# A change to a kernel

A Trainium2 kernel in raw Bass for eight cores. Each change is traced through the code before it is run; then its result is given, and at the end why.

## The inputs

From the reference program:

~~~python
D_MODEL = 1024
BATCH = 8
SEQ = 2048
DEPTH = 1
DEC_BATCH = 32
DEC_SEQ = 16
S5_GROUP = 16
S5_GROUPS = 32
S5_WIDTH = S5_GROUP * S5_GROUPS
S5_STATE = 64
LRU_WIDTH = D_MODEL
LRU_HEADS = 16
LRU_HEAD_DIM = LRU_WIDTH // LRU_HEADS
LRU_C = 8.0
CONV_W = 4
IN_COLS = 2 * S5_WIDTH + 2 * LRU_WIDTH + 2 * D_MODEL
EPS = 1e-6
DT_MIN = 1e-3
DT_MAX = 1e-1
def setup_inputs(seed: int = 0) -> dict:
    key = jax.random.key(seed)
    ks = jax.random.split(key, 32)
    f = jnp.float32
    nrm = lambda k, s, sc: sc * jax.random.normal(k, s, f)
    x_prompt = nrm(ks[0], (BATCH, SEQ, D_MODEL), 1.0)
    x_sample = nrm(ks[1], (DEC_BATCH, DEC_SEQ, D_MODEL), 1.0)
    state_s5 = nrm(ks[2], (DEPTH, DEC_BATCH, S5_GROUPS, S5_STATE, 2), 0.3)
    state_lru = nrm(ks[3], (DEPTH, DEC_BATCH, LRU_WIDTH), 0.5)
    state_conv = nrm(ks[4], (DEPTH, DEC_BATCH, CONV_W - 1, LRU_WIDTH), 1.0)
    ln_gain = 1.0 + nrm(ks[5], (DEPTH, D_MODEL), 0.05)
    w_in = nrm(ks[6], (DEPTH, D_MODEL, IN_COLS), D_MODEL ** -0.5)
    s5_lambda_re = -0.5 * jnp.exp(nrm(ks[7], (DEPTH, S5_GROUPS, S5_STATE), 0.05))
    s5_lambda_im = (math.pi * jnp.arange(S5_STATE, dtype=f)[None, None, :]
                    + nrm(ks[8], (DEPTH, S5_GROUPS, S5_STATE), 0.02))
    s5_log_dt = jax.random.uniform(ks[9], (DEPTH, S5_GROUPS), f,
                                   math.log(DT_MIN), math.log(DT_MAX))
    s5_b_re = nrm(ks[10], (DEPTH, S5_GROUPS, S5_STATE, S5_GROUP), (2.0 * S5_GROUP) ** -0.5)
    s5_b_im = nrm(ks[11], (DEPTH, S5_GROUPS, S5_STATE, S5_GROUP), (2.0 * S5_GROUP) ** -0.5)
    s5_c_re = nrm(ks[12], (DEPTH, S5_GROUPS, S5_GROUP, S5_STATE), S5_STATE ** -0.5)
    s5_c_im = nrm(ks[13], (DEPTH, S5_GROUPS, S5_GROUP, S5_STATE), S5_STATE ** -0.5)
    s5_d = nrm(ks[14], (DEPTH, S5_GROUPS, S5_GROUP), 1.0)
    w_glu = nrm(ks[15], (DEPTH, S5_WIDTH, S5_WIDTH), S5_WIDTH ** -0.5)
    b_glu = nrm(ks[16], (DEPTH, S5_WIDTH), 0.01)
    conv_w = nrm(ks[17], (DEPTH, CONV_W, LRU_WIDTH), CONV_W ** -0.5)
    conv_b = nrm(ks[18], (DEPTH, LRU_WIDTH), 0.01)
    lru_wa = nrm(ks[19], (DEPTH, LRU_HEADS, LRU_HEAD_DIM, LRU_HEAD_DIM), LRU_HEAD_DIM ** -0.5)
    lru_ba = nrm(ks[20], (DEPTH, LRU_HEADS, LRU_HEAD_DIM), 0.01)
    lru_wx = nrm(ks[21], (DEPTH, LRU_HEADS, LRU_HEAD_DIM, LRU_HEAD_DIM), LRU_HEAD_DIM ** -0.5)
    lru_bx = nrm(ks[22], (DEPTH, LRU_HEADS, LRU_HEAD_DIM), 0.01)
    a_c = jax.random.uniform(ks[23], (DEPTH, LRU_WIDTH), f, 0.9, 0.999)
    a_base = a_c ** (1.0 / LRU_C)
    lru_lambda = jnp.log(a_base) - jnp.log1p(-a_base)
    w_pa = nrm(ks[24], (DEPTH, S5_WIDTH, D_MODEL), S5_WIDTH ** -0.5)
    w_pb = nrm(ks[25], (DEPTH, LRU_WIDTH, D_MODEL), LRU_WIDTH ** -0.5)
    w_out = nrm(ks[26], (DEPTH, D_MODEL, D_MODEL), D_MODEL ** -0.5)
    final_gain = 1.0 + nrm(ks[27], (D_MODEL,), 0.05)
    return {'x_prompt': x_prompt, 'x_sample': x_sample, 'state_s5': state_s5,
            'state_lru': state_lru, 'state_conv': state_conv, 'ln_gain': ln_gain,
            'w_in': w_in, 's5_lambda_re': s5_lambda_re, 's5_lambda_im': s5_lambda_im,
            's5_log_dt': s5_log_dt, 's5_b_re': s5_b_re, 's5_b_im': s5_b_im,
            's5_c_re': s5_c_re, 's5_c_im': s5_c_im, 's5_d': s5_d, 'w_glu': w_glu,
            'b_glu': b_glu, 'conv_w': conv_w, 'conv_b': conv_b, 'lru_wa': lru_wa,
            'lru_ba': lru_ba, 'lru_wx': lru_wx, 'lru_bx': lru_bx, 'lru_lambda': lru_lambda,
            'w_pa': w_pa, 'w_pb': w_pb, 'w_out': w_out, 'final_gain': final_gain}
~~~

## The kernel

This version passes the check below. Parts that the changes do not touch are left out, as marked.

~~~python
import numpy as np
import concourse.bass as bass
import concourse.mybir as mybir
from concourse.bass_utils import run_bass_kernel_spmd
F32 = mybir.dt.float32
BF16 = mybir.dt.bfloat16
I32 = mybir.dt.int32
AF = mybir.ActivationFunctionType
ALU = mybir.AluOpType
NCORES = 8
D = 1024
NTOK = 2048 + 64
NT, HB, NU = 704, 352, 3
NC = NT // 8
NPC = 80
NBLK, NPAIR = 17, 9
RING = 8
NXR = 12
PAD, GB = 4, 358
NG = 2 * NT + 2 * GB
NCP = NC
TWO_PI = float(2 * np.pi)
KZ, KC, K1, K8, NK = 0, 8, 8, 15, 16
FV_CW, FV_CB, FV_BA, FV_BX, FV_LAM, FV_BG, FV_LNG, NFV = 0, 32, 40, 48, 56, 64, 68, 76
class Arena:
    def __init__(self, ap, off=0):
        self.ap = ap
        self.off = off
    def take(self, shape, dt=F32):
        n = int(np.prod(shape[1:]))
        words = (n + 1) // 2 if dt == BF16 else n
        assert self.off + words <= self.ap.shape[1], (self.off, words, self.ap.shape)
        v = self.ap[:, self.off:self.off + words]
        self.off += words
        if dt != F32:
            v = v.bitcast(dt)
        if len(shape) == 3:
            v = v.rearrange("p (a b) -> p a b", b=shape[2])
        elif len(shape) == 4:
            v = v.rearrange("p (a b c) -> p a b c", b=shape[2], c=shape[3])
        return v
class Chain:
    def __init__(self, eng, sem):
        self.eng, self.sem, self.n, self.prior = eng, sem, 0, None
    def ready(self):
        if self.prior is not None:
            self.eng.wait_ge(*self.prior)
        return self.eng
    def put(self, ins, sem=None):
        if sem is None:
            self.n += 1
            ins.then_inc(self.sem, 1)
            self.prior = (self.sem, self.n)
        else:
            ins.then_inc(sem, 1)
            self.prior = (sem, 1)
ZBS = 13
ZCS = (0, 1, 1, 1, 1, 2, 2, 3, 0)
GLU_Z = {(0, 2): (0, 0), (1, 2): (1, 0)}
GLU_REC = {1: (0, 1), 2: (1, 1), 3: (0, 2), 4: (1, 2)}
def zb_at(stage, a, b):
    for n in range(a, b):
        yield stage, n // 3, n % 3
def zcs_of(j):
    a = ZBS + sum(ZCS[:j])
    return zb_at("zc", a, a + ZCS[j])
def glu_of(j):
    if j in GLU_REC:
        yield ("glu",) + GLU_REC[j]
# ... lines 70 to 197 left out
FRONT = ("norm", "ua", "za", "zb", "ub", "merge", "out")
COLS = {"ua": 0, "za": 4, "ub": 8, "zb": 16, "ga": 24, "gb": 32, "pa": 40, "pb": 48}
# ... lines 200 to 217 left out
def build_program():
    nc = bass.Bass("TRN2", target_bir_lowering=False)
    def din(name, shape, dt=F32):
        return nc.dram_tensor(name, list(shape), dt, kind="ExternalInput").ap()
    def dout(name, shape, dt=F32):
        return nc.dram_tensor(name, list(shape), dt, kind="ExternalOutput").ap()
    def dmid(name, shape, dt):
        return nc.dram_tensor(name, list(shape), dt, kind="Internal").ap()
    def sb(name, shape, dt=F32):
        return nc.alloc_sbuf_tensor(name, list(shape), dt).ap()
    def sem(name):
        return nc.alloc_semaphore(name)
# ... lines 230 to 257 left out
    ybz_w = sb("ybz_w", [128, 8448])
    gz_w = sb("gz_w", [128, 4224])
    ring = [sb(f"ring{i}", [128, 1024], BF16) for i in range(RING)]
    wab_w = sb("wab_w", [128, 1024])
# ... lines 262 to 274 left out
    R = sb("R", [128, 24512])
    slot = [nc.alloc_psum_tensor(f"slot{i}", [128, 1024], F32).ap() for i in range(4)]
    szb = ybz_w.bitcast(BF16).rearrange("p (j t) -> p j t", j=8)
    sza = gz_w.bitcast(BF16).rearrange("p (j t) -> p j t", j=4)
    wa_bd = wab_w[:, 0:512].bitcast(BF16).rearrange("p (a b) -> p a b", b=128)
    wx_bd = wab_w[:, 512:1024].bitcast(BF16).rearrange("p (a b) -> p a b", b=128)
    w_glu = glu_w.bitcast(BF16).rearrange("p (a b) -> p a b", b=512)
    A = Arena(R)
# ... lines 283 to 292 left out
    BcT = A.take([128, 16, 2, 128], BF16)
    Cc2 = A.take([128, 16, 2, 128], BF16)
    sga = [R[:, off:off + 1056].bitcast(BF16) for off in [4224 + 1056 * k for k in range(4)] + [1056 * k for k in range(4)]]
    A = Arena(R, T_off)
# ... lines 297 to 299 left out
    A = Arena(R, T_off)
    ma = [A.take([128, NT]) for _ in range(2)]
    mb = [A.take([128, NT]) for _ in range(2)]
    sgb = [A.take([128, NT], BF16) for _ in range(2)]
    mT = A.take([128, 8, NTOK], BF16)
    xr = [A.take([128, D]) for _ in range(3)]
    fg = A.take([128, D])
    xr += [glu_w, wab_w] + [R[:, 1056 * k:1056 * k + D] for k in range(3)] + [gz_w[:, D * k:D * k + D] for k in range(4)]
    w_out = R[:, 4224:4224 + 4096].bitcast(BF16).rearrange("p (a b) -> p a b", b=1024)
    junkB = ybz_w[:, 0:512].bitcast(BF16)
    xt = [R[:, 2816 + 1024 * i:2816 + 1024 * i + 1024] for i in range(4)]
    ln = wab_w
    b2 = glu_w[:, 0:512].rearrange("p (r a b) -> p r a b", r=2, b=16)
    c2 = glu_w[:, 512:1024].rearrange("p (r a b) -> p r a b", r=2, b=16)
    Gz = [ybz_w[:, 2048 * r:2048 * r + 2048].rearrange("p (a b c) -> p a b c", a=16, b=8) for r in range(2)]
    A = Arena(ybz_w, 4224)
    junk = [A.take([128, D], BF16) for _ in range(2)]
    TA, TB = (A.take([128, 8, 8, 16]) for _ in range(2))
    dmask = A.take([128, 512])
    Kv = TA.rearrange("p a b c -> p (a b c)")[:, 0:256].bitcast(BF16)
    A = Arena(R[:, T_off:T_end])
    PWre, PWim = (A.take([128, 16, NK]) for _ in range(2))
    Bre, Bim = (A.take([128, 16, 16]) for _ in range(2))
    xsb = [A.take([128, D], BF16) for _ in range(8)]
    A = Arena(R[:, K_off:])
    KA, KG, MAG = (A.take([128, 16, NK]) for _ in range(3))
    pNI = A.take([128, 16, NK], I32)
    pNF, pHS, PC, PS_, FRK = (A.take([128, 16, NK]) for _ in range(5))
    tb = A.take([128, 16, 16])
    CHT = A.take([128, 16, NC])
    cNI, FRC, cHS = CS.bitcast(I32), CC, CC
    A = Arena(small)
    prm = A.take([128, 3, 16])
    kvec = A.take([128, NK])
    cvec = A.take([128, NC])
    dt_, are, angt, nr, t1, t2, den, cre, cim, FRK8 = (A.take([128, 16]) for _ in range(10))
    yv, av, xv, zv, z2, pv = (A.take([128, 8]) for _ in range(6))
    lam_re, lam_im, logdt = prm[:, 0, :], prm[:, 1, :], prm[:, 2, :]
    ncim = sb("ncim", [128, 16, 16])
    tmpR, tmpI = small[:, 0:40].rearrange("p (a b) -> p a b", b=5), small[:, 40:80].rearrange("p (a b) -> p a b", b=5)
    front, side, wl = tables()
    place = {key: n for n, key in enumerate(wl)}
    def bc_last(ap2, n):
        return ap2.unsqueeze(2).broadcast_to([128, ap2.shape[1], n])
    def bc_mid(ap2, n):
        return ap2.unsqueeze(1).broadcast_to([128, n, ap2.shape[1]])
    def grp(ap4, two, gi):
        return ap4[two * 64:two * 64 + 64, gi, :, :].rearrange("p a b -> p (a b)")
    def rows_of(b):
        return min(128, NTOK - 128 * b), 128 * b
    def fs(key):
        return slot[front[key] % 2]
    def ss(key):
        return slot[2 + side[key] % 2]
    def halves(ps):
        return ps.rearrange("p (b x) -> p b x", b=2)[:, :, 0:HB]
    def two(ap):
        return ap.rearrange("p (b x) -> p b x", b=2)
    def unit(ap, u):
        return ap[:, NT * u:NT * u + NT]
    def wide(u):
        return HB if u < 2 else GB
    def tap_in(key, u, w):
        return fs(key).rearrange("p (b x) -> p b x", b=2)[:, :, 1 + w:1 + w + wide(u)]
    def sample_v(key):
        return fs(key)[:, 798:874].rearrange("p (s l) -> p s l", l=19)
    def part(ap, u):
        return ap[:, NT * u:NT * u + 2 * wide(u)]
    def gaps(ap):
        return ap[:, 2048:NG].rearrange("p (s l) -> p s l", l=19)
    def gated(key, u):
        return ss(key).rearrange("p (b x) -> p b x", b=2)[:, :, 0:wide(u)]
    s_fvl = sem("fvl")
    s_par, s_ln, s_small, s_mid = (sem(n) for n in ("par", "lnl", "smalls", "mid"))
    s_glw, s_wab = sem("glw"), sem("wab")
    s_vs, s_dt, s_ka, s_mag, s_fr, s_hs, s_ch, s_hs2, s_av, s_xv, s_r8 = (
        sem(n) for n in ("vs", "dt", "ka", "mag", "fr", "hs", "ch", "hs2", "avd", "xvd", "r8d"))
    s_pw, s_gz, s_bce, s_c2, s_nc, s_kv, s_te = (
        sem(n) for n in ("pw", "gz", "bce", "c2d", "ncd", "kvd", "te"))
    s_id = sem("idl")
    s_xl = [sem(f"xl{i}") for i in range(4)]
    s_sq, s_sd, s_rcp, s_xb, s_hT, s_pad = (sem(n) for n in ("sq", "sd", "rcp", "xb", "hTd", "pad"))
    s_f, s_s = sem("f"), sem("s")
    s_wd = [sem(f"wd{i}") for i in range(RING)]
    s_ua, s_za, s_zb, s_ga = (sem(n) for n in ("uad", "zad", "zbd", "gad"))
    s_du = [sem(f"du{u}") for u in range(NU)]
    s_u8 = [sem(f"u8{u}") for u in range(NU)]
    s_dy = [sem(f"dy{u}") for u in range(NU)]
    s_ya = [sem(f"ya{u}") for u in range(NU)]
    s_zd, s_z1, s_v, s_spf, s_sp, s_ge, s_gsg, s_gtm, s_yg = (
        sem(n) for n in ("zd", "z1", "v", "spf", "spd", "ge", "gsgd", "gtmd", "yg"))
    s_ub, s_hp, s_cv, s_xcb, s_r, s_i, s_a2, s_a, s_q, s_g1, s_gg, s_gap, s_scan, s_yb, s_hst = (
        sem(n) for n in ("ubd", "hp", "cv", "xcbd", "r", "i", "a2d", "a", "q", "g1", "ggd", "gapd", "scan", "ybd", "hstd"))
    s_tgb, s_ma, s_mb, s_mT, s_wo, s_fg = (sem(n) for n in ("tgb", "mad", "mbd", "mTd", "wo", "fgd"))
    s_xr = [sem(f"xr{i}") for i in range(NXR)]
    s_yst = [sem(f"yst{i}") for i in range(NXR)]
    s_ra, s_sqB, s_sdB, s_rcB, s_fin, s_out = (sem(n) for n in ("ra", "sqB", "sdB", "rcB", "fin", "outs"))
    fdone, sdone = [], []
    for stage, k, u in plan():
# ... lines 399 to 435 left out
        def xrload(b):
            n, r0 = rows_of(b)
            e.dma_start(out=xr[b % NXR][0:n, :], in_=x_all[r0:r0 + n, :]).then_inc(s_xr[b % NXR], 16)
        def xload(b):
            n, r0 = rows_of(b)
            if b >= 4:
                e.wait_ge(s_xb, b - 3)
            e.dma_start(out=xt[b % 4][0:n, :], in_=x_all[r0:r0 + n, :]).then_inc(s_xl[b % 4], 16)
# ... lines 444 to 493 left out
    def pe(e):
        def bank_ab(key):
            f = front[key]
            if f >= 2:
                e.wait_ge(*fdone[f - 2])
            return fs(key)
        def bank_cd(key):
            s = side[key]
            if s >= 2:
                e.wait_ge(*sdone[s - 2])
            return ss(key)
        def chunk(name, k, u):
            n = place[name, k]
            if u == 0:
                e.wait_ge(s_wd[n % RING], 16 * (n // RING + 1))
            return ring[n % RING].rearrange("p (a b) -> p a b", b=128)
        def win(name, k, u, out):
            w = chunk(name, k, u)
            t0 = PAD + NT * u
            for h in range(2):
                for kk in range(8):
                    m = e.matmul(out[:, 512 * h:512 * h + HB], lhsT=w[:, kk, :], rhs=hT[:, kk, t0:t0 + HB], start=kk == 0, stop=kk == 7)
                t0 += HB
            return m
        e.wait_ge(s_id, 16)
        e.wait_ge(s_pad, 3)
        for stage, k, u in plan():
# ... lines 521 to 560 left out
            elif stage == "kv":
                psv = bank_cd((stage, k, u, 0)).rearrange("p (w x) -> p w x", w=2)
                e.wait_ge(s_nc, 1)
                for gp in range(16):
                    for w in range(2):
# ... lines 566 to 592 left out
            elif stage == "y":
                if u == 0:
                    e.wait_ge(s_te, 8)
                    e.wait_ge(s_c2, 4)
                e.wait_ge(s_sp, 2 * u + k + 1)
                for q in range(2):
                    psv = bank_cd((stage, k, u, q)).rearrange("p (b x) -> p b x", b=2)[:, :, 0:HB].rearrange("p b (g c) -> p b g c", g=4)
                    i = 2 * k + q
                    for term in range(3):
                        for gl in range(4):
                            for w in range(2):
                                g = 8 * i + 2 * gl + w
                                gp, h = 4 * i + gl, slice(64 * w, 64 * w + 64)
                                if term == 0:
                                    m = e.matmul(psv[:, w, gl, :], lhsT=Toep[:, 16 * w + gp, :], rhs=U8[u][:, g % 8, g // 8, :], start=gl == 0, stop=False)
                                else:
                                    m = e.matmul(psv[:, w, gl, :], lhsT=Cc2[h, gp, term - 1, :], rhs=Sp[k][term - 1][h, 4 * q + gl, :], start=False, stop=term == 2 and gl == 3)
                    m.then_inc(s_s, 1)
            elif stage == "glu":
# ... lines 612 to 622 left out
            elif stage in ("gr", "gi"):
                if n3 == 0:
                    e.wait_ge(s_wab, 32)
                e.wait_ge(s_xcb, n3 + 1)
                w = wa_bd if stage == "gr" else wx_bd
                out = bank_cd((stage, k, u, 0))
                for h in range(2):
# ... lines 630 to 665 left out
    def act(e):
        e.dma_start(out=prm, in_=s5prm_h).then_inc(s_par, 16)
        e.dma_start(out=kvec, in_=kvec_h).then_inc(s_par, 16)
        e.dma_start(out=fvec, in_=fvec_h).then_inc(s_fvl, 16)
        e.dma_start(out=b2, in_=s5b_h).then_inc(s_small, 16)
        e.dma_start(out=c2, in_=s5c_h).then_inc(s_small, 16)
        def squares(p):
            for b in range(2 * p, min(2 * p + 2, NBLK)):
                m, _ = rows_of(b)
                e.wait_ge(s_xl[b % 4], 16 * (b // 4 + 1))
                if b >= 2:
                    e.wait_ge(s_sq, b - 1)
                e.activation(out=junk[b % 2][0:m, :], in_=xt[b % 4][0:m, :], func=AF.Square, accum_out=statA[0:m, b % 4, 0:1]).then_inc(s_sq, 1)
        def roots(p):
            m, _ = rows_of(2 * p)
            st = statA[0:m, 2 * p % 4:2 * p % 4 + min(2, NBLK - 2 * p), :]
            e.wait_ge(s_sq, min(2 * p + 2, NBLK))
            e.activation(out=st[:, :, 1], in_=st[:, :, 0], func=AF.Sqrt, bias=1e-6, scale=1.0 / D).then_inc(s_sd, 1)
        e.wait_ge(s_par, 32)
        e.activation(out=dt_, in_=logdt, func=AF.Exp).then_inc(s_dt, 1)
        e.wait_ge(s_ka, 1)
        e.activation(out=MAG, in_=KA, func=AF.Exp).then_inc(s_mag, 1)
        e.wait_ge(s_av, 1)
        e.activation(out=xv, in_=av, func=AF.Exp, scale=-1.0).then_inc(s_xv, 1)
        squares(0)
        e.wait_ge(s_fr, 1)
        e.activation(out=PS_, in_=FRK, func=AF.Sin, scale=TWO_PI).then_inc(s_hs, 1)
        e.activation(out=pHS, in_=FRK, func=AF.Sin, scale=TWO_PI / 2).then_inc(s_hs, 1)
        roots(0)
        squares(1)
        roots(1)
        for stage, k, u in plan("act"):
            key = (stage, k, u)
            n = 3 * k + u
            if stage in ("ua", "za", "zb", "ub", "merge"):
                e.wait_ge(s_f, front[key] + 1)
            if stage == "norm":
                e.wait_ge(s_f, front[key] + 1)
                r0 = PAD + 256 * k
                psv = fs(key).bitcast(BF16).rearrange("p (b k t) -> p b k t", b=2, t=128)
                if k < NPAIR - 1:
                    e.copy(out=hT[:, :, r0:r0 + 256].rearrange("p k (b t) -> p b k t", b=2), in_=psv).then_inc(s_hT, 1)
                else:
                    e.copy(out=hT[:, :, r0:r0 + 64], in_=psv[:, 0, :, 0:64]).then_inc(s_hT, 1)
                if k + 2 < NPAIR:
                    squares(k + 2)
                    roots(k + 2)
                if k == 8:
                    e.wait_ge(s_ch, 1)
                    e.activation(out=CS, in_=FRC, func=AF.Sin, scale=TWO_PI).then_inc(s_hs2, 1)
                    e.wait_ge(s_hs2, 1)
                    e.activation(out=cHS, in_=FRC, func=AF.Sin, scale=TWO_PI / 2).then_inc(s_hs2, 1)
                    e.wait_ge(s_hs2, 2)
                    e.activation(out=cHS, in_=cHS, func=AF.Square).then_inc(s_hs2, 1)
                    e.wait_ge(s_hs2, 3)
                    e.activation(out=CC, in_=cHS, func=AF.Identity, scale=-2.0, bias=1.0).then_inc(s_hs2, 1)
                    e.wait_ge(s_r8, 1)
                    e.copy(out=R8T[:, :, 1:NC], in_=bc_last(R8, NC - 1)).then_inc(s_hs2, 1)
                    e.wait_ge(s_small, 32)
                    e.activation(out=ncim, in_=c2[:, 1, :, :], func=AF.Identity, scale=-1.0).then_inc(s_nc, 1)
            elif stage == "ua":
                if u == 2:
                    e.wait_ge(s_xb, NBLK)
                e.copy(out=ua[u][:, :, k, :].rearrange("p t (b c) -> p b t c", b=2),
                       in_=halves(fs(key)).rearrange("p b (c t) -> p b t c", t=8)).then_inc(s_ua, 1)
            elif stage == "za":
                e.activation(out=unit(sza[:, k, :], u).rearrange("p (t b c) -> p b t c", t=8, b=2),
                             in_=halves(fs(key)).rearrange("p b (c t) -> p b t c", t=8), func=AF.Silu).then_inc(s_za, 1)
            elif stage == "zb":
                if n == 0:
                    e.wait_ge(s_s, side["kv", 0, 0, 0] + 1)
                elif n == 12:
                    e.wait_ge(s_s, side["toep", 3, 0, 0] + 1)
                e.activation(out=two(unit(szb[:, k, :], u)), in_=halves(fs(key)), func=AF.Silu).then_inc(s_zb, 1)
            elif stage == "zc":
                e.wait_ge(s_s, side[stage, k, u, 0] + 1)
                e.activation(out=two(unit(szb[:, k, :], u)), in_=halves(ss((stage, k, u, 0))), func=AF.Silu).then_inc(s_zb, 1)
            elif stage == "bct":
                if k == 0:
                    e.wait_ge(s_ch, 1)
                e.wait_ge(s_s, side[stage, k, u, 0] + 1)
                e.copy(out=BcT[:, 4 * k:4 * k + 4, :, :].rearrange("p a r x -> p (a r x)"), in_=ss((stage, k, u, 0))).then_inc(s_bce, 1)
            elif stage == "toep":
                e.wait_ge(s_s, side[stage, k, u, 0] + 1)
                for h in range(2):
                    t = 2 * k + h
                    e.copy(out=Toep[:, :, 16 * t:16 * t + 16], in_=ss((stage, k, u, 0))[:, 512 * h:512 * h + 512].rearrange("p (g x) -> p g x", x=16)).then_inc(s_te, 1)
            elif stage == "y":
                for q in range(2):
                    e.wait_ge(s_s, side[stage, k, u, q] + 1)
                    psv = ss((stage, k, u, q)).rearrange("p (b x) -> p b x", b=2)[:, :, 0:HB].rearrange("p b (g c) -> p b g c", g=4)
                    e.activation(out=U8[u][:, :, 2 * k + q, :].rearrange("p (g w) c -> p w g c", w=2), in_=psv, func=AF.Gelu_apprx_tanh).then_inc(s_ge, 1)
            elif stage == "glu":
                for q in range(2):
                    b = 24 + 2 * k + q
                    e.wait_ge(s_s, side[stage, k, u, q] + 1)
                    g = halves(ss((stage, k, u, q)))
                    e.activation(out=g, in_=g, func=AF.Tanh, bias=hv[:, b:b + 1], scale=0.5).then_inc(s_gsg, 1)
            elif stage == "ub":
                s = k % 2
# ... lines 766 to 769 left out
                if u == 2:
                    e.copy(out=sample_v(key)[:, :, 0:3], in_=halo[:, k, 1:5, :]).then_inc(s_hp, 1)
                    e.wait_ge(s_hp, k + 1)
                m = e.activation(out=part(xc[s], u).rearrange("p (b x) -> p b x", b=2), in_=tap_in(key, u, 3), func=AF.Identity,
                                 scale=fvec[:, FV_CW + 4 * k + 3:FV_CW + 4 * k + 4], bias=fvec[:, FV_CB + k:FV_CB + k + 1])
                if u == 2:
                    e.copy(out=halo[:, k, 0, :], in_=fs(key)[:, 795:798])
                    m = e.copy(out=halo[:, k, 1:5, :], in_=sample_v(key)[:, :, 16:19])
                m.then_inc(s_ub, 1)
            elif stage in ("gr", "gi"):
# ... lines 780 to 782 left out
                if u == 0 and k >= 2:
                    e.wait_ge(s_yb, k - 1)
                    e.wait_ge(s_hst, k - 1)
                dst, b, done = (rb[s], k, s_r) if stage == "gr" else (ig[s], 8 + k, s_i)
                e.wait_ge(s_s, side[stage, k, u, 0] + 1)
                e.activation(out=part(dst, u).rearrange("p (b x) -> p b x", b=2), in_=gated((stage, k, u, 0), u), func=AF.Tanh, bias=hv[:, b:b + 1], scale=0.5).then_inc(done, 1)
            elif stage == "exp":
                e.wait_ge(s_r, 3 * k + 3)
                if k >= 1:
                    e.wait_ge(s_gg, k)
                e.activation(out=a2, in_=rb[k % 2], func=AF.Exp, scale=clam[:, k:k + 1], bias=clam[:, k:k + 1]).then_inc(s_a2, 1)
            elif stage == "sqrt":
                e.wait_ge(s_a2, k + 1)
                for v in range(NU if k == 7 else 1):
                    o = part(a2, v) if k == 7 else a2
                    e.activation(out=o, in_=o, func=AF.Sqrt, bias=0.25, scale=-0.25).then_inc(s_q, 1)
            elif stage == "decay":
                e.wait_ge(s_a2, k + 1)
                e.activation(out=rb[k % 2], in_=rb[k % 2], func=AF.Exp, scale=hv[:, 16 + k:17 + k], bias=hv[:, 16 + k:17 + k]).then_inc(s_a, 1)
            elif stage == "ga":
                if n == 0:
# ... lines 804 to 808 left out
                e.wait_ge(s_s, side[stage, k, u, 0] + 1)
                e.activation(out=two(unit(sga[k], u)), in_=halves(ss((stage, k, u, 0))), func=AF.Tanh, scale=0.5).then_inc(s_ga, 1)
            elif stage == "merge":
                if n == 0:
                    e.wait_ge(s_yb, 7)
                    e.wait_ge(s_hst, 7)
                if n >= 2:
                    e.wait_ge(s_mb, n - 1)
                e.activation(out=two(sgb[n % 2]), in_=halves(fs(key)), func=AF.Tanh, scale=0.5).then_inc(s_tgb, 1)
            elif stage == "out":
                m, _ = rows_of(k)
# ... lines 820 to 823 left out
                else:
                    e.wait_ge(s_sqB, k)
                e.activation(out=junkB[0:m, :], in_=xr[k % NXR][0:m, :], func=AF.Square, accum_out=st[:, 0:1]).then_inc(s_sqB, 1)
                e.wait_ge(s_sqB, k + 1)
                e.activation(out=st[:, 1:2], in_=st[:, 0:1], func=AF.Sqrt, bias=1e-6, scale=1.0 / D).then_inc(s_sdB, 1)
    def dve(e):
        c = Chain(e, s_vs)
        def tt(out, a, b, op, to=None):
            c.put(c.ready().tensor_tensor(out=out, in0=a, in1=b, op=op), to)
        def ts(out, a, s1, op0, s2=None, op1=None):
            if op1 is None:
                c.put(c.ready().tensor_scalar(out=out, in0=a, scalar1=s1, scalar2=None, op0=op0))
            else:
                c.put(c.ready().tensor_scalar(out=out, in0=a, scalar1=s1, scalar2=s2, op0=op0, op1=op1))
        def cp(out, a):
            c.put(c.ready().tensor_copy(out=out, in_=a))
        def norm(b):
            n, _ = rows_of(b)
            p = b // 2
            if b == 0:
                e.wait_ge(s_ln, 16)
            if b % 2 == 0:
                pair = statA[0:n, b % 4:b % 4 + min(2, NBLK - b), :]
                e.wait_ge(s_sd, p + 1)
                e.reciprocal(out=pair[:, :, 2], in_=pair[:, :, 1]).then_inc(s_rcp, 1)
                e.wait_ge(s_rcp, p + 1)
            if b >= 8:
                e.wait_ge(s_f, front["norm", p - 4, (p - 4) // 3] + 1)
            e.scalar_tensor_tensor(out=xsb[b % 8][0:n, :], in0=xt[b % 4][0:n, :], scalar=statA[0:n, b % 4, 2:3], in1=ln[0:n, :], op0=ALU.mult, op1=ALU.mult).then_inc(s_xb, 1)
        def family(half, k0, Xre, Xim):
            G = slice(8 * half, 8 * half + 8)
            def pw(p):
                return p[:, G, k0:k0 + 8].unsqueeze(3).broadcast_to([128, 8, 8, 16])
            def bb(x):
                return x[:, G, :].unsqueeze(2).broadcast_to([128, 8, 8, 16])
            tt(TA, pw(PWre), bb(Xre), ALU.mult)
            tt(TB, pw(PWim), bb(Xim), ALU.mult)
            yield G
            tt(TA, pw(PWre), bb(Xim), ALU.mult)
            tt(TB, pw(PWim), bb(Xre), ALU.mult)
            yield G
        def glu(k, u):
            yz = sza[:, :, NT * u:NT * u + NT]
            if k == 0:
                e.wait_ge(s_ya[u], 128)
                e.wait_ge(s_za, 4 * u + 4)
                e.tensor_tensor(out=yz.rearrange("p i (t c) -> p i t c", t=8), in0=ua[u].rearrange("p t i c -> p i t c"),
                                in1=yz.rearrange("p i (t c) -> p i t c", t=8), op=ALU.mult).then_inc(s_gtm, 1)
            e.wait_ge(s_gtm, u + 1)
            for q in range(2):
                e.wait_ge(s_gsg, 4 * u + 2 * k + q + 1)
                o = two(yz[:, 2 * k + q, :])
                e.scalar_tensor_tensor(out=o, in0=halves(ss(("glu", k, u, q))), scalar=1.0, in1=o, op0=ALU.add, op1=ALU.mult).then_inc(s_yg, 1)
        def finish(v):
            I, B = part(ig[1], v), part(rb[1], v)
# ... lines 879 to 886 left out
            if v == 2:
                e.tensor_copy(out=gaps(ig[1])[:, :, 2], in_=hst[:, 7, 1:5])
                e.memset(gaps(rb[1])[:, :, 2], 0.0).then_inc(s_gap, 1)
                e.wait_ge(s_gap, 8)
            first = hst[:, 7, 0:1] if v == 0 else rb[1][:, NT * v - 1:NT * v]
            if v > 0:
                e.wait_ge(s_scan, 7 + v)
# ... lines 894 to 898 left out
            if v == 2:
                Y = szb[:, 7, 2048:NTOK].rearrange("p (s l) -> p s l", l=16)
                m = e.tensor_tensor(out=Y, in0=gaps(rb[1])[:, :, 3:19], in1=Y, op=ALU.mult)
            m.then_inc(s_yb, 1)
        flat = lambda ap: ap.rearrange("p a b c -> p a (b c)")
        e.memset(hT[:, :, 0:PAD], 0.0).then_inc(s_pad, 1)
        e.memset(identp[:, 128:240], 0.0).then_inc(s_pad, 1)
# ... lines 906 to 909 left out
        ts(angt, angt, 1.0 / TWO_PI, ALU.mult)
        tt(KA, bc_last(are, NK), bc_mid(kvec, 16), ALU.mult, to=s_ka)
        lamv = fvec[:, FV_LAM:FV_LAM + 8]
        e.wait_ge(s_fvl, 16)
        ts(yv, lamv, -1.0, ALU.mult)
        tt(av, yv, lamv, ALU.max, to=s_av)
        tt(KG, bc_last(angt, NK), bc_mid(kvec, 16), ALU.mult)
        cp(pNI, KG)
        cp(pNF, pNI)
        tt(FRK, KG, pNF, ALU.subtract, to=s_fr)
        cp(FRK8, FRK[:, :, K8])
        tt(nr, lam_re, lam_re, ALU.mult)
        tt(t2, lam_im, lam_im, ALU.mult)
        tt(den, nr, t2, ALU.add)
        c.put(c.ready().reciprocal(out=den, in_=den))
        e.wait_ge(s_xv, 1)
        ts(zv, xv, 2.0, ALU.add)
        c.put(c.ready().reciprocal(out=zv, in_=zv))
        tt(zv, zv, xv, ALU.mult)
        tt(z2, zv, zv, ALU.mult)
        ts(pv, z2, 1.0 / 11, ALU.mult, 1.0 / 9, ALU.add)
        for cst in (1.0 / 7, 1.0 / 5, 1.0 / 3, 1.0):
            tt(pv, pv, z2, ALU.mult)
            ts(pv, pv, cst, ALU.add)
        tt(pv, pv, zv, ALU.mult)
        ts(yv, yv, 0.0, ALU.max)
        c.put(c.ready().scalar_tensor_tensor(out=pv, in0=pv, scalar=2.0, in1=yv, op0=ALU.mult, op1=ALU.add))
        ts(clam, pv, -8.0, ALU.mult)
        ts(hv[:, 0:8], fvec[:, FV_BA:FV_BA + 8], 0.5, ALU.mult)
        ts(hv[:, 8:16], fvec[:, FV_BX:FV_BX + 8], 0.5, ALU.mult)
        ts(hv[:, 16:24], clam, 0.5, ALU.mult)
        ts(hv[:, 24:28], fvec[:, FV_BG:FV_BG + 4], 0.5, ALU.mult)
        norm(0)
        e.wait_ge(s_mag, 1)
        c.put(c.ready().tensor_copy(out=R8, in_=MAG[:, :, K8]), s_r8)
        e.wait_ge(s_hs, 2)
        tt(PWim, MAG, PS_, ALU.mult)
        tt(pHS, pHS, pHS, ALU.mult)
        ts(PC, pHS, -2.0, ALU.mult, 1.0, ALU.add)
        tt(PWre, MAG, PC, ALU.mult)
        norm(1)
        lbim = PWim[:, :, K1]
        ts(nr, PWre[:, :, K1], -1.0, ALU.add)
        tt(t1, nr, lam_re, ALU.mult)
        tt(t2, lbim, lam_im, ALU.mult)
        tt(t1, t1, t2, ALU.add)
        norm(2)
        tt(cre, t1, den, ALU.mult)
        tt(t1, lbim, lam_re, ALU.mult)
        tt(t2, nr, lam_im, ALU.mult)
        tt(t1, t1, t2, ALU.subtract)
        tt(cim, t1, den, ALU.mult)
        norm(3)
        e.wait_ge(s_small, 32)
        bre, bim = b2[:, 0, :, :], b2[:, 1, :, :]
        tt(Bre, bc_last(cre, 16), bre, ALU.mult)
        tt(tb, bc_last(cim, 16), bim, ALU.mult)
        tt(Bre, Bre, tb, ALU.subtract)
        norm(4)
        tt(Bim, bc_last(cre, 16), bim, ALU.mult)
# ... lines 970 to 973 left out
        tt(CHT, bc_last(FRK8, NC), bc_mid(cvec, 16), ALU.mult)
        norm(6)
        cp(cNI, CHT)
        cp(FRC, cNI)
        norm(7)
        tt(FRC, CHT, FRC, ALU.subtract, to=s_ch)
        for half in range(2):
            norm(8 + 4 * half)
            for r, G in enumerate(family(half, KZ, Bre, Bim)):
                m = c.ready().tensor_tensor(out=flat(Gz[r][:, G]), in0=flat(TA), in1=flat(TB), op=ALU.add if r else ALU.subtract)
                if r:
                    m.then_inc(s_gz, 1)
                    c.prior = (s_gz, half + 1)
                else:
                    c.put(m)
                norm(9 + 4 * half + r)
            norm(11 + 4 * half)
        norm(16)
        for half in range(2):
            for r, G in enumerate(family(half, KC, c2[:, 0, :, :], c2[:, 1, :, :])):
                o = Cc2[:, G, r, :]
                if r == 0:
                    m = c.ready().tensor_tensor(out=o, in0=flat(TA), in1=flat(TB), op=ALU.subtract)
                else:
                    m = c.ready().scalar_tensor_tensor(out=o, in0=flat(TA), scalar=-1.0, in1=flat(TB), op0=ALU.mult, op1=ALU.subtract)
                m.then_inc(s_c2, 1)
                c.prior = (s_c2, 2 * half + r + 1)
        c.ready()
        e.wait_ge(s_hs2, 5)
        for stage, k, u in plan():
            key = (stage, k, u)
            n = 3 * k + u
            if stage == "kv":
                e.wait_ge(s_s, side["kv", 0, 0, 0] + 1)
                e.wait_ge(s_mid, 96)
                for w in range(2):
                    psv = ss(("kv", 0, 0, 0)).rearrange("p (w x) -> p w x", w=2)[:, w, 0:256]
                    e.tensor_tensor(out=Kv[:, 256 * w:256 * w + 256], in0=psv, in1=dmask[:, 256 * w:256 * w + 256], op=ALU.add).then_inc(s_kv, 1)
            elif stage == "z":
                v = 2 * u + k
                G = slice(8 * k, 8 * k + 8)
                cc, cs, r8 = CC[:, G, :], CS[:, G, :], R8T[:, G, :]
                fl = lambda ap: ap.rearrange("p a c -> p (a c)")
                if v > 0:
                    e.wait_ge(s_sp, v)
                if v == 0:
                    e.wait_ge(s_f, front["norm", 8, 2] + 1)
                if v == 4:
                    for tab in (CC, CS):
                        e.tensor_copy(out=tab[:, :, 80:88].rearrange("p a (s c) -> p a s c", c=2), in_=tab[:, :, 0:2].unsqueeze(2).broadcast_to([128, 16, 4, 2])).then_inc(s_vs, 1)
                    e.memset(R8T[:, :, 80:88:2], 0.0).then_inc(s_vs, 1)
                    e.wait_ge(s_vs, c.n + 3)
                nf = 1 if u < 2 else 5
                for q in range(2):
                    sl = slice(4 * q, 4 * q + 4)
                    psv = ss((stage, k, u, q)).rearrange("p (b x) -> p b x", b=2)[:, :, 0:HB].rearrange("p b (g r c) -> p b g r c", g=2, r=2)
                    four = lambda ap: ap[:, sl, :].rearrange("p (b g) c -> p b g c", b=2)
                    e.wait_ge(s_s, side[stage, k, u, q] + 1)
                    e.tensor_tensor(out=four(ZR), in0=psv[:, :, :, 0, :], in1=four(cc), op=ALU.mult)
                    e.tensor_tensor(out=four(S1), in0=psv[:, :, :, 1, :], in1=four(cs), op=ALU.mult)
                    e.tensor_tensor(out=four(ZI), in0=psv[:, :, :, 1, :], in1=four(cc), op=ALU.mult)
                    e.tensor_tensor(out=four(S2), in0=psv[:, :, :, 0, :], in1=four(cs), op=ALU.mult).then_inc(s_zd, 1)
                r8b = R8[:, G].unsqueeze(2).broadcast_to([128, 8, nf])
                e.tensor_tensor(out=tmpR[:, :, 0:nf], in0=s5st[:, 0, G, 0:nf], in1=r8b, op=ALU.mult)
                e.tensor_tensor(out=tmpI[:, :, 0:nf], in0=s5st[:, 1, G, 0:nf], in1=r8b, op=ALU.mult).then_inc(s_v, 1)
                e.wait_ge(s_zd, 2 * v + 2)
                e.tensor_tensor(out=ZR, in0=ZR, in1=S1, op=ALU.add)
                e.tensor_tensor(out=ZI, in0=ZI, in1=S2, op=ALU.subtract).then_inc(s_z1, 1)
                e.wait_ge(s_v, 5 * v + 1)
                e.wait_ge(s_z1, v + 1)
# ... lines 1044 to 1052 left out
                e.tensor_tensor(out=S2, in0=WI, in1=cs, op=ALU.mult)
                e.tensor_tensor(out=S1, in0=WR, in1=cc, op=ALU.mult)
                e.tensor_tensor(out=ZI, in0=WR, in1=cs, op=ALU.mult)
                e.tensor_tensor(out=ZR, in0=WI, in1=cc, op=ALU.mult).then_inc(s_v, 1)
                e.wait_ge(s_v, 5 * v + 5)
                if (k, u) in GLU_Z:
                    glu(*GLU_Z[k, u])
                if v > 1:
                    e.wait_ge(s_s, side["y", k, u - 1, 1] + 1)
                e.tensor_tensor(out=Sp[k][0][:, :, 1:NC], in0=S1[:, :, 0:NC - 1], in1=S2[:, :, 0:NC - 1], op=ALU.subtract).then_inc(s_vs, 1)
                e.tensor_tensor(out=Sp[k][1][:, :, 1:NC], in0=ZR[:, :, 0:NC - 1], in1=ZI[:, :, 0:NC - 1], op=ALU.add).then_inc(s_vs, 1)
                c.n += 2 if v != 4 else 5
                e.wait_ge(s_vs, c.n)
                for r in range(2):
# ... lines 1067 to 1070 left out
                e.wait_ge(s_spf, v + 1)
                last = slice(NC - 1, NC) if u < 2 else slice(NPC - 1, NPC)
                e.tensor_tensor(out=s5st[:, 0, G, 0:1], in0=S1[:, :, last], in1=S2[:, :, last], op=ALU.subtract)
                m = e.tensor_tensor(out=s5st[:, 1, G, 0:1], in0=ZR[:, :, last], in1=ZI[:, :, last], op=ALU.add)
                if u == 2:
                    e.tensor_tensor(out=s5st[:, 0, G, 1:5], in0=S1[:, :, 81:88:2], in1=S2[:, :, 81:88:2], op=ALU.subtract)
                    m = e.tensor_tensor(out=s5st[:, 1, G, 1:5], in0=ZR[:, :, 81:88:2], in1=ZI[:, :, 81:88:2], op=ALU.add)
                m.then_inc(s_sp, 1)
            elif stage == "rec" and k == 8:
                finish(u)
            elif stage == "rec":
# ... lines 1082 to 1084 left out
                def tap(v, w):
                    if w == 0:
                        e.wait_ge(s_ub, 3 * k + v + 1)
                    else:
                        e.wait_ge(s_cv, 9 * k + 3 * v + w)
                    o = part(xc[sn], v).rearrange("p (b x) -> p b x", b=2)
                    e.scalar_tensor_tensor(out=o, in0=tap_in(("ub", k, v), v, w), scalar=cw[w], in1=o, op0=ALU.mult, op1=ALU.add).then_inc(s_cv, 1)
                def cast(v):
                    m = 3 * k + v
                    if m == 0:
                        e.wait_ge(s_s, side["y", 1, 2, 1] + 1)
                    if m >= 2:
                        was = (m - 2) // 3, (m - 2) % 3, 0
                        e.wait_ge(s_s, max(side[("gr",) + was], side[("gi",) + was]) + 1)
                    e.wait_ge(s_cv, 3 * m + 3)
                    e.tensor_copy(out=xcb[m % 2][:, 0:2 * wide(v)], in_=part(xc[sn], v)).then_inc(s_xcb, 1)
# ... lines 1101 to 1125 left out
                if old:
# ... lines 1127 to 1131 left out
                    Y = szb[:, j, 2048:NTOK].rearrange("p (s l) -> p s l", l=16)
                    e.tensor_tensor(out=Y, in0=gaps(rb[so])[:, :, 3:19], in1=Y, op=ALU.mult).then_inc(s_yb, 1)
            elif stage == "merge":
# ... lines 1135 to 1145 left out
                for h in range(2):
                    nat = lambda ap: two(ap)[:, h, :].rearrange("p (c t) -> p c t", t=8)
                    m = e.scalar_tensor_tensor(out=nat(ma[b]), in0=nat(unit(sga[k], u)), scalar=1.0,
                                               in1=halves(ss((stage, k, u, 0)))[:, h, :].rearrange("p (t c) -> p c t", t=8), op0=ALU.add, op1=ALU.mult)
# ... lines 1150 to 1156 left out
            elif stage == "out":
                m, _ = rows_of(k)
                st = statB[0:m, k % NXR, :]
                X = xr[k % NXR][0:m, :]
# ... lines 1161 to 1169 left out
    def pool(e):
        src = {"ua": 0, "za": 4, "ub": 8, "zb": 16, "ga": 24, "gb": 32}
        def load(n):
            name, k = wl[n]
            if n >= RING:
                was, kw = wl[n - RING]
                if was in ("pa", "pb"):
                    e.wait_ge(s_s, side["merge", kw, 2, 0 if was == "pa" else 1] + 1)
                else:
                    if was == "ga" or was == "zb" and (was, kw, 2) not in front:
                        e.wait_ge(s_s, side["zc" if was == "zb" else was, kw, 2, 0] + 1)
                    else:
                        e.wait_ge(s_f, front["merge" if was == "gb" else was, kw, 2] + 1)
            if name == "pa":
                e.dma_start(out=ring[n % RING][:, 0:512], in_=w_pa_h[k]).then_inc(s_wd[n % RING], 16)
            elif name == "pb":
                e.dma_start(out=ring[n % RING], in_=w_pb_h[k]).then_inc(s_wd[n % RING], 16)
            else:
                e.dma_start(out=ring[n % RING], in_=w_in_h[src[name] + k]).then_inc(s_wd[n % RING], 16)
        e.dma_start(out=identp[:, 0:128], in_=ident_h).then_inc(s_id, 16)
        for n in range(4):
            load(n)
        e.dma_start(out=ident, in_=ident_h).then_inc(s_mid, 16)
        e.dma_start(out=cvec, in_=cvec_h).then_inc(s_mid, 16)
        e.dma_start(out=dmask, in_=dmask_h).then_inc(s_mid, 16)
        e.dma_start(out=hst, in_=st_h_h).then_inc(s_mid, 16)
        e.dma_start(out=halo, in_=st_halo_h).then_inc(s_mid, 16)
        e.dma_start(out=s5st, in_=st_s5_h).then_inc(s_mid, 16)
        e.wait_ge(s_xb, 12)
        for n in range(4, RING):
            load(n)
        for stage, k, u in plan():
            n = 3 * k + u
            for name in {"zc": ("zb",), "merge": ("gb", "pa", "pb")}.get(stage, (stage,)):
                if u == 2 and name in COLS and place[name, k] + RING < len(wl):
                    load(place[name, k] + RING)
            if stage == "merge" and u == 2 and k == 3:
                e.wait_ge(s_ma, 12)
                for kk in range(8):
                    e.dma_start(out=w_out[:, kk, :], in_=w_out_h[:, kk, :]).then_inc(s_wo, 16)
            if stage == "z" and u == 1 and k == 0:
                e.wait_ge(s_c2, 4)
                e.wait_ge(s_kv, 2)
                e.dma_start(out=w_glu, in_=w_glu_h).then_inc(s_glw, 16)
                e.wait_ge(s_xb, NBLK)
                e.dma_start(out=wa_bd, in_=wa_h).then_inc(s_wab, 16)
                e.dma_start(out=wx_bd, in_=wx_h).then_inc(s_wab, 16)
            elif stage == "rec" and k > 0 and u == 0:
                e.wait_ge(s_scan, k if k < 8 else 10)
                e.tensor_copy(out=hst[:, k - 1, 0:1], in_=rb[(k - 1) % 2][:, 2047:2048])
                e.tensor_copy(out=hst[:, k - 1, 1:5], in_=gaps(rb[(k - 1) % 2])[:, :, 18]).then_inc(s_hst, 1)
# ... lines 1221 to 1227 left out
_CACHE = {}
def _host_layout(inp, core):
    f = np.float32
    g = lambda k: np.asarray(inp[k], dtype=f)
    b0 = 4 * core
    d = {}
    d["x_all"] = np.ascontiguousarray(np.concatenate([g("x_prompt")[core], g("x_sample")[b0:b0 + 4].reshape(64, D)], axis=0))
    return d
def _shared_layout(inp):
    f = np.float32
    g = lambda k: np.asarray(inp[k], dtype=f)
    d = {}
    w_in = g("w_in")[0]
    d["w_in_h"] = np.ascontiguousarray(w_in.reshape(8, 128, 40, 128).transpose(2, 1, 0, 3).reshape(40, 128, 1024))
    fm = lambda w, kc: np.ascontiguousarray(w.reshape(kc, 128, w.shape[1]).transpose(1, 0, 2))
    d["w_glu_h"] = fm(g("w_glu")[0], 4)
    fc = lambda w, kc: np.ascontiguousarray(w.reshape(kc, 128, 8, 128).transpose(2, 1, 0, 3).reshape(8, 128, kc * 128))
    d["w_pa_h"] = fc(g("w_pa")[0], 4)
    d["w_pb_h"] = fc(g("w_pb")[0], 8)
    d["w_out_h"] = fm(g("w_out")[0], 8)
    for nm, src in (("wa_h", "lru_wa"), ("wx_h", "lru_wx")):
# ... lines 1249 to 1253 left out
        d[nm] = bd
    vecf = lambda v: np.ascontiguousarray(v.reshape(-1, 128).T)
    fv = np.zeros((128, NFV), f)
    cw = g("conv_w")[0]
# ... lines 1258 to 1264 left out
    d["fvec_h"] = fv
    d["ln_h"] = np.ascontiguousarray(np.broadcast_to(g("ln_gain")[0][None, :], (128, D)))
    d["fg_h"] = np.ascontiguousarray(np.broadcast_to(g("final_gain")[None, :], (128, D)))
    def gp_layout(a):
        sh = a.shape[2:]
        a = a.reshape(16, 2, 64, *sh)
        perm = (1, 2, 0) + tuple(range(3, 3 + len(sh)))
        return np.ascontiguousarray(a.transpose(*perm).reshape(128, 16, *sh))
    lam_re, lam_im = g("s5_lambda_re")[0], g("s5_lambda_im")[0]
    logdt = np.broadcast_to(g("s5_log_dt")[0][:, None], (32, 64))
    d["s5prm_h"] = np.ascontiguousarray(np.stack([gp_layout(lam_re), gp_layout(lam_im), gp_layout(np.ascontiguousarray(logdt))], axis=1))
    d["s5b_h"] = np.ascontiguousarray(np.stack([gp_layout(g("s5_b_re")[0]), gp_layout(g("s5_b_im")[0])], axis=1))
    cT = lambda c: gp_layout(np.ascontiguousarray(c.transpose(0, 2, 1)))
    d["s5c_h"] = np.ascontiguousarray(np.stack([cT(g("s5_c_re")[0]), cT(g("s5_c_im")[0])], axis=1))
    dd = g("s5_d")[0].reshape(16, 2, 16)
# ... lines 1280 to 1305 left out
def kernel(**inputs):
# ... lines 1307 to 1317 left out
    R = res.results
# ... lines 1319 to 1321 left out
    def s5_out(o, idx):
        a = o[:, :, :, idx].reshape(2, 64, 2, 16, len(idx))
        return a.transpose(4, 3, 0, 1, 2).reshape(len(idx), 32, 64, 2)
    def h_out(o, idx):
        return o[:, :, idx].transpose(2, 1, 0).reshape(len(idx), D)
    def c_out(o, idx):
        return o[:, :, idx, :].transpose(2, 3, 1, 0).reshape(len(idx), 3, D)
# ... lines 1329 to 1337 left out
~~~

## The check

Each version is built for the chip and then run in the instruction-level simulator with its race detector on. The run must end, and the outputs must be finite and agree with the reference within bounds. A version can fail by a data race, a semaphore race, a deadlock, NaN or inf, wrong values, a read of memory that it has not written, or a refusal by the build. The simulator fills memory that was never written with NaN and refuses most reads of bytes that still belong to an earlier tile.

## Change 1, to the kernel above

~~~diff
--- before.py
+++ after.py
@@ -316,6 +316,7 @@
     junk = [A.take([128, D], BF16) for _ in range(2)]
     TA, TB = (A.take([128, 8, 8, 16]) for _ in range(2))
     dmask = A.take([128, 512])
+    QA, QB = (gz_w[:, 1024 * i:1024 * i + 1024].rearrange("p (a b c) -> p a b c", a=8, b=8) for i in range(2))
     Kv = TA.rearrange("p a b c -> p (a b c)")[:, 0:256].bitcast(BF16)
     A = Arena(R[:, T_off:T_end])
     PWre, PWim = (A.take([128, 16, NK]) for _ in range(2))
@@ -369,7 +370,7 @@
         return ap[:, 2048:NG].rearrange("p (s l) -> p s l", l=19)
     def gated(key, u):
         return ss(key).rearrange("p (b x) -> p b x", b=2)[:, :, 0:wide(u)]
-    s_fvl = sem("fvl")
+    s_fvl, s_cf = sem("fvl"), sem("cfam")
     s_par, s_ln, s_small, s_mid = (sem(n) for n in ("par", "lnl", "smalls", "mid"))
     s_glw, s_wab = sem("glw"), sem("wab")
     s_vs, s_dt, s_ka, s_mag, s_fr, s_hs, s_ch, s_hs2, s_av, s_xv, s_r8 = (
@@ -687,6 +688,8 @@
         e.activation(out=MAG, in_=KA, func=AF.Exp).then_inc(s_mag, 1)
         e.wait_ge(s_av, 1)
         e.activation(out=xv, in_=av, func=AF.Exp, scale=-1.0).then_inc(s_xv, 1)
+        e.wait_ge(s_small, 32)
+        e.activation(out=ncim, in_=c2[:, 1, :, :], func=AF.Identity, scale=-1.0).then_inc(s_nc, 1)
         squares(0)
         e.wait_ge(s_fr, 1)
         e.activation(out=PS_, in_=FRK, func=AF.Sin, scale=TWO_PI).then_inc(s_hs, 1)
@@ -710,7 +713,7 @@
                 if k + 2 < NPAIR:
                     squares(k + 2)
                     roots(k + 2)
-                if k == 8:
+                if k == 7:
                     e.wait_ge(s_ch, 1)
                     e.activation(out=CS, in_=FRC, func=AF.Sin, scale=TWO_PI).then_inc(s_hs2, 1)
                     e.wait_ge(s_hs2, 1)
@@ -721,14 +724,14 @@
                     e.activation(out=CC, in_=cHS, func=AF.Identity, scale=-2.0, bias=1.0).then_inc(s_hs2, 1)
                     e.wait_ge(s_r8, 1)
                     e.copy(out=R8T[:, :, 1:NC], in_=bc_last(R8, NC - 1)).then_inc(s_hs2, 1)
-                    e.wait_ge(s_small, 32)
-                    e.activation(out=ncim, in_=c2[:, 1, :, :], func=AF.Identity, scale=-1.0).then_inc(s_nc, 1)
             elif stage == "ua":
                 if u == 2:
                     e.wait_ge(s_xb, NBLK)
                 e.copy(out=ua[u][:, :, k, :].rearrange("p t (b c) -> p b t c", b=2),
                        in_=halves(fs(key)).rearrange("p b (c t) -> p b t c", t=8)).then_inc(s_ua, 1)
             elif stage == "za":
+                if n == 0:
+                    e.wait_ge(s_c2, 4)
                 e.activation(out=unit(sza[:, k, :], u).rearrange("p (t b c) -> p b t c", t=8, b=2),
                              in_=halves(fs(key)).rearrange("p b (c t) -> p b t c", t=8), func=AF.Silu).then_inc(s_za, 1)
             elif stage == "zb":
@@ -946,7 +949,7 @@
         tt(PWim, MAG, PS_, ALU.mult)
         tt(pHS, pHS, pHS, ALU.mult)
         ts(PC, pHS, -2.0, ALU.mult, 1.0, ALU.add)
-        tt(PWre, MAG, PC, ALU.mult)
+        tt(PWre, MAG, PC, ALU.mult, to=s_pw)
         norm(1)
         lbim = PWim[:, :, K1]
         ts(nr, PWre[:, :, K1], -1.0, ALU.add)
@@ -989,15 +992,6 @@
                 norm(9 + 4 * half + r)
             norm(11 + 4 * half)
         norm(16)
-        for half in range(2):
-            for r, G in enumerate(family(half, KC, c2[:, 0, :, :], c2[:, 1, :, :])):
-                o = Cc2[:, G, r, :]
-                if r == 0:
-                    m = c.ready().tensor_tensor(out=o, in0=flat(TA), in1=flat(TB), op=ALU.subtract)
-                else:
-                    m = c.ready().scalar_tensor_tensor(out=o, in0=flat(TA), scalar=-1.0, in1=flat(TB), op0=ALU.mult, op1=ALU.subtract)
-                m.then_inc(s_c2, 1)
-                c.prior = (s_c2, 2 * half + r + 1)
         c.ready()
         e.wait_ge(s_hs2, 5)
         for stage, k, u in plan():
@@ -1017,6 +1011,7 @@
                 if v > 0:
                     e.wait_ge(s_sp, v)
                 if v == 0:
+                    e.wait_ge(s_c2, 4)
                     e.wait_ge(s_f, front["norm", 8, 2] + 1)
                 if v == 4:
                     for tab in (CC, CS):
@@ -1195,6 +1190,19 @@
         e.dma_start(out=hst, in_=st_h_h).then_inc(s_mid, 16)
         e.dma_start(out=halo, in_=st_halo_h).then_inc(s_mid, 16)
         e.dma_start(out=s5st, in_=st_s5_h).then_inc(s_mid, 16)
+        c = Chain(e, s_cf)
+        e.wait_ge(s_pw, 1)
+        e.wait_ge(s_nc, 1)
+        e.wait_ge(s_small, 32)
+        flat = lambda ap: ap.rearrange("p a b c -> p a (b c)")
+        for half in range(2):
+            G = slice(8 * half, 8 * half + 8)
+            for r, (cr, ci) in enumerate(((c2[:, 0, :, :], c2[:, 1, :, :]), (ncim, c2[:, 0, :, :]))):
+                for q, pw, cc in ((QA, PWre, cr), (QB, PWim, ci)):
+                    c.put(c.ready().tensor_tensor(out=q, in0=pw[:, G, KC:KC + 8].unsqueeze(3).broadcast_to([128, 8, 8, 16]),
+                                                  in1=cc[:, G, :].unsqueeze(2).broadcast_to([128, 8, 8, 16]), op=ALU.mult))
+                c.ready().tensor_tensor(out=Cc2[:, G, r, :], in0=flat(QA), in1=flat(QB), op=ALU.subtract).then_inc(s_c2, 1)
+                c.prior = (s_c2, 2 * half + r + 1)
         e.wait_ge(s_xb, 12)
         for n in range(4, RING):
             load(n)
~~~

### Trace

1. Hunks in order.
 - `QA, QB` are two fp32 [128,8,8,16] views of `gz_w` words 0..2047, the memory of `sza`.
 - `s_cf` is a new semaphore.
 - ACT: the `ncim` activation (`s_nc`) moves before `squares(0)`.
 - ACT: the `CS`/`CC`/`R8T` block (`s_hs2`) moves from norm k=8 to k=7.
 - ACT `za` gains `wait_ge(s_c2, 4)` at n=0.
 - DVE: `PWre` now signals `s_pw`; the loop filling `Cc2` is removed; `z` at v=0 gains `wait_ge(s_c2, 4)`.
 - Pool: a loop fills `Cc2`, before `wait_ge(s_xb, 12)`.

2. Arithmetic of the Pool loop. The old r=0 gave PWre·c_re − PWim·c_im, and the new `(c2[0], c2[1])` gives the same. The old r=1 gave −(PWre·c_im) − PWim·c_re. The new one takes QA = PWre·ncim and QB = PWim·c_re, then QA − QB, with `ncim = -c_im`. The values agree. `KC:KC + 8` is 8:16 of NK=16. `flat(QA)` is [128,8,128], matching `Cc2[:, G, r, :]`. All operands are in SBUF, and GpSimd may run `tensor_tensor` there.

3. Pool chain. The first trip has `prior` None. QA gives `s_cf`=1; QB waits for 1 and gives 2; the subtract waits for 2 and raises `s_c2` to 1. The next QA waits `s_c2`≥1, so it does not overwrite operands still being read. A middle trip (half 0, r=1) has `s_cf` 3 and 4 and `s_c2`=2. The last has `s_cf` 7 and 8 and `s_c2`=4. The Trainium skill's GPSIMD page says consecutive Pool instructions are no barrier between the cores; here each dependent step has a semaphore wait.

4. Are the inputs ready? `PWim` is put on `s_vs`; the following `pHS` multiply waits for it, and the chain leads to `PWre`, which raises `s_pw`. So `s_pw`≥1 covers both tables. `s_nc`≥1 covers `ncim`, and `s_small`≥32 covers both DMAs of `b2` and `c2`. Each input has a writer and a wait.

5. Chain counts on DVE. With `to=s_pw`, `put` leaves `c.n` alone and `s_vs` is not raised, so both lose one. The next op, `ts(nr, ...)`, waits on `(s_pw, 1)`. The removed loop took its eight `tt` puts out of both counts too. Later waits such as `wait_ge(s_vs, c.n + 3)` therefore still match. The printed code has no other increment of `s_pw`.

6. What did the removed loop order? It wrote `TA`/`TB`, and `Kv` lies in `TA`. Now `c.prior` before `c.ready()` is `(s_gz, 2)`, so the last Gz op, which reads `TA` and `TB`, is complete before `Kv` is written. The readers of `Cc2` on PE still use `wait_ge(s_c2, 4)`. The `w_glu` DMA over `c2` waits on the same count.

7. Does anything overwrite `PWre`/`PWim` while Pool reads? They lie at the start of `R[:, T_off:T_end]`. The DVE z work would be the next writer there; it waits `s_c2`≥4 at v=0, before its first tensor op. Later v follow on the same engine. `kv` writes only `Kv` in `ybz_w`.

8. Does `QA`/`QB` meet another use of `gz_w`? `sza` is first written by `za` on ACT, which waits `s_c2`≥4 at n=0 and so follows every Pool read and write. The `xr` views there are later still. `glu` reads `sza` only after `s_za`.

9. Early `ncim`. ACT waits `s_small`≥32 on DMAs it issued itself; nothing there depends on later ACT work. `ncim` is its own tensor. The increment of `s_nc` occurs once, and the PE wait for 1 holds.

10. Block at k=7. By then all squares and roots are issued, since the last call is at k=6 with p=8. `s_ch` comes after DVE `norm(7)`. PE's pair 7 needs rows 14 and 15, which DVE normalises after `s_ch`, so the wait is already met. `FRC` is `CC` and `cNI` is `CS`; both are last touched by the op that raises `s_ch`. The block ends with `s_hs2`=5, as DVE awaits.

11. Deadlock? Pool now stops at `s_pw`, before ring loads 4 to 7. `s_pw` needs x loads, ACT roots and DVE work, with `norm(0)` among them, and none of these needs ring slots 4 to 7. `ident` and the first four chunks are issued earlier. ACT's wait at `za` depends on Pool's loop, and the ACT work that the loop needs is issued earlier. No cycle.

12. Does the moved write of `Cc2` land on bytes still in use? It may now run beside the DVE work after `PWre`, that is `tb`, `CHT` and the `xt` reads. The K arena needs 9·256 + 256 + 1408 = 3968 words from `K_off`. `BcT` and `Cc2` take 2048 words each. If `K_off` were the offset of `BcT`, `Cc2` would cover FRK, `tb` and most of `CHT`, and only FRK would be closed, by `s_hs`. The lines defining `K_off` and the order of the arena are left out.

13. What do printed sizes say? The merge arena is 1408 + 1408 + 704 + 8448 + 3072 + 1024 = 16064 words; if it ends R exactly, `T_off` is 8448. `xt` ends at 6912, so the T arena clears it. `BcT` is guarded by `s_ch` at `bct` k=0, which shows that `BcT` probably meets the K arena. That fits both an arena starting at an earlier table and ending inside `BcT`, and one starting at `BcT`. `Cc2` has no printed guard of its own to decide it.

14. Weighing. Every visible dependency of the moved loop has a line: inputs (`s_pw`, `s_nc`, `s_small`), scratch (`za` wait), table overwrite (`z` wait) and consumers. The riskiest new access is Pool's early write of `Cc2`. The `s_hs` wait before `PWre` closes FRK, while `tb` and `CHT` depend on an unseen offset. No printed line proves an overlap, so a pass is forecast, with a data race as the main alternative.

Verdict before the run: it passes the check (chance of passing: 60 in 100).

### Result

The version passed the check. It also gave the right result on a Trainium2 chip.

## Why change 1 passed

A near version failed with a data race:

~~~text
RaceCondition: Single-core race (core 0)
WRITE(R) without proper synchronization with prior op READ(R) which is Pool instruction #19, but this WRITE is only synchronized with Pool instructions through #4.
Prior Instruction I-6464 :  PL TensorTensor out=[dt.float32@gz_w_set:[[4224, 128], [1, 1024]]] in=[dt.float32@R_set+8456:[[24512, 128], [16, 8], [1, 8], [0, 16]], dt.float32@ncim_set:[[256, 128], [16, 8], [0, 8], [1, 16]]] op=AluOpType.mult  update:S[cfam]++1
[cut]
~~~

From that version to this one:

~~~diff
--- before.py
+++ after.py
@@ -1012,4 +1012,5 @@
                     e.wait_ge(s_sp, v)
                 if v == 0:
+                    e.wait_ge(s_c2, 4)
                     e.wait_ge(s_f, front["norm", 8, 2] + 1)
                 if v == 4:
~~~

The easiest place to break is the reuse of R. `PWre, PWim` stand first in `Arena(R[:, T_off:T_end])`. Pool now reads them, and DVE's `z` work likely writes those bytes next (the left-out arena lines would show it).

In the earlier kernel DVE filled `Cc2` itself, and `c.prior = (s_c2, 2 * half + r + 1)` followed by `c.ready()` made it wait for `s_c2` = 4 before `z`. With the loop on Pool, `e.wait_ge(s_c2, 4)` at v=0 takes that part: each subtract waits for its QA and QB, so count 4 follows every table read.

The near version lacks only that line. Its message names a Pool multiply reading `R_set+8456` with `ncim` and writing `gz_w` words 0 to 1023. That is half 0, r=1, QA: 8448 plus KC of 8, so `T_off` is 8448. The unnamed WRITE(R) was ordered only through Pool #4, and the read was #19; DVE in `z` is the likely writer.

The rule comes from code and message: a buffer read by another engine may be rewritten only after a wait covering its last read. The Trainium skill's architecture page agrees: engines run in parallel and meet only through semaphores.

The trace in hindsight. The forecast was right. Step 7 decided it: the `z` wait stands before the first tensor op that could overwrite the tables.

Step 10 is false in "both are last touched by the op that raises `s_ch`": that op touches `FRC`, while `CS` as `cNI` is last read by `cp(FRC, cNI)`, which the chain orders before it. Step 12 is false, under its own assumption, in "most of `CHT`": `Cc2` would span words 2048 to 4095 and `CHT` 2560 to 3967, so all of it.

Steps 12 and 13 rested on left-out offsets. The message confirms 8448, and the run leaves no overlap of `Cc2` unordered.

To carry over. When a block moves to another engine and reads tables whose memory is later reused, find the next writer of those bytes and the wait that orders it after the last read; the wait that left with the block must be replaced.
